# A change to a kernel

A Trainium2 kernel in Tile. Each change is traced through the code before it is run; then its result is given, and at the end why.

## The inputs

From the reference program:

~~~python
D_MODEL = 2048
BATCH = 1
SEQ = 256
DEPTH = 1
D_MIX = D_MODEL
HEAD_DIM = 128
ATT_HEADS = (D_MIX // 2) // HEAD_DIM
D_ATT = ATT_HEADS * HEAD_DIM
D_RNN = D_MIX - D_ATT
RNN_BLOCKS = 8
RNN_BLOCK = D_RNN // RNN_BLOCKS
CONV_WIDTH = 4
LRU_C = 8.0
Q_BLOCK = 128
COL_Q = 0
COL_K = COL_Q + D_ATT
COL_V = COL_K + D_ATT
COL_F = COL_V + D_ATT
COL_RX = COL_F + ATT_HEADS
COL_RG = COL_RX + D_RNN
D_IN_PROJ = COL_RG + D_RNN
N_GROUPS = 4
EXPERTS_PER_GROUP = 8
N_EXPERTS = N_GROUPS * EXPERTS_PER_GROUP
TOP_K_INNER = 2
D_EXPERT = D_MODEL // 8
D_PLE = 256
FORGET_BIAS_INIT = 2.0
EPS = 1e-6
kernel_name = "hymba_fox_rglru_hmoe_layer"
_drawn_inputs = setup_inputs
def setup_inputs(seed: int = 0) -> dict:
    key = jax.random.key(seed)
    ks = jax.random.split(key, 32)
    f32 = jnp.float32
    def nrm(k, shape, scale):
        return jax.random.normal(k, shape, f32) * scale
    def gain(k, shape):
        return 1.0 + 0.02 * jax.random.normal(k, shape, f32)
    u = jax.random.uniform(ks[12], (DEPTH, D_RNN), f32, 0.9, 0.999)
    s_lam = u ** (1.0 / LRU_C)
    lru_lambda = jnp.log(s_lam) - jnp.log1p(-s_lam)
    return {
        "x": nrm(ks[0], (BATCH, SEQ, D_MODEL), 1.0),
        "p": nrm(ks[1], (DEPTH, BATCH, SEQ, D_PLE), 1.0),
        "mix_norm": gain(ks[2], (DEPTH, D_MODEL)),
        "w_in": nrm(ks[3], (DEPTH, D_MODEL, D_IN_PROJ), D_MODEL ** -0.5),
        "b_forget": FORGET_BIAS_INIT + 0.1 * jax.random.normal(ks[4], (DEPTH, ATT_HEADS), f32),
        "q_norm": gain(ks[5], (DEPTH, HEAD_DIM)),
        "k_norm": gain(ks[6], (DEPTH, HEAD_DIM)),
        "conv_w": nrm(ks[7], (DEPTH, CONV_WIDTH, D_RNN), CONV_WIDTH ** -0.5),
        "conv_b": nrm(ks[8], (DEPTH, D_RNN), 0.02),
        "w_rec_gate": nrm(ks[9], (DEPTH, RNN_BLOCKS, RNN_BLOCK, RNN_BLOCK), RNN_BLOCK ** -0.5),
        "b_rec_gate": nrm(ks[10], (DEPTH, D_RNN), 0.02),
        "w_in_gate": nrm(ks[11], (DEPTH, RNN_BLOCKS, RNN_BLOCK, RNN_BLOCK), RNN_BLOCK ** -0.5),
        "b_in_gate": nrm(ks[13], (DEPTH, D_RNN), 0.02),
        "lru_lambda": lru_lambda,
        "w_out": nrm(ks[14], (DEPTH, D_MIX, D_MODEL), D_MIX ** -0.5),
        "ffn_norm": gain(ks[15], (DEPTH, D_MODEL)),
        "w_router_group": nrm(ks[16], (DEPTH, D_MODEL, N_GROUPS), D_MODEL ** -0.5),
        "w_router_expert": nrm(ks[17], (DEPTH, D_MODEL, N_EXPERTS), D_MODEL ** -0.5),
        "w_expert_gate": nrm(ks[18], (DEPTH, N_EXPERTS, D_MODEL, D_EXPERT), D_MODEL ** -0.5),
        "w_expert_up": nrm(ks[19], (DEPTH, N_EXPERTS, D_MODEL, D_EXPERT), D_MODEL ** -0.5),
        "w_expert_down": nrm(ks[20], (DEPTH, N_EXPERTS, D_EXPERT, D_MODEL), D_EXPERT ** -0.5),
        "ple_norm": gain(ks[21], (DEPTH, D_MODEL)),
        "w_ple_gate": nrm(ks[22], (DEPTH, D_MODEL, D_MODEL), D_MODEL ** -0.5),
        "w_ple_up": nrm(ks[23], (DEPTH, D_PLE, D_MODEL), D_PLE ** -0.5),
    }
def setup_inputs(seed=0):
    import zlib
    import numpy as np
    out = dict(_drawn_inputs(seed))
    spreads = {}
    factors = {'mix_norm': 3.762,
     'q_norm': 6.427,
     'k_norm': 6.849,
     'b_rec_gate': 8.0,
     'b_in_gate': 8.0,
     'ffn_norm': 2.916,
     'ple_norm': 8.0}
    for name, (base, spread) in spreads.items():
        noise = np.random.default_rng([zlib.crc32(name.encode()), seed]).standard_normal(out[name].shape)
        drawn = base * np.exp(spread * noise) if base else spread * noise
        out[name] = __import__('jax').numpy.asarray(drawn.astype(out[name].dtype))
    for name, factor in factors.items():
        out[name] = (out[name] * factor).astype(out[name].dtype)
    return out
~~~

## The kernel

This version passes the check below. Parts that the changes do not touch are left out, as marked.

~~~python
from collections import deque
from contextlib import ExitStack
import concourse.bass as bass
import concourse.tile as tile
from concourse import bass_utils, mybir
from concourse.bass import ds, ts
from concourse.masks import make_identity
from concourse._compat import with_exitstack
F32 = mybir.dt.float32
F32R = mybir.dt.float32r
BF16 = mybir.dt.bfloat16
I32 = mybir.dt.int32
# ... lines 13 to 15 left out
AX = mybir.AxisListType
PSUM = bass.MemoryType.PSUM
P = 128
S = 256
D = 2048
KT = D // P
NH = 8
DH = 128
NE = 32
CAP = 64
EPS = 1e-6
RING = 6
RING2 = 4
RING3 = 7
NEG = 1e30
# ... lines 31 to 44 stand in the diff
    w = mk("l1p_w")
    nc.vector.tensor_scalar(den, e, 2.0, None, ALU.add)
    nc.vector.reciprocal(den, den)
    nc.vector.tensor_tensor(z, e, den, ALU.mult)
    nc.vector.tensor_tensor(w, z, z, ALU.mult)
# ... lines 50 to 55 left out
def hymba_layer_kernel(ctx, tc, x, xT, gains, w_in, w_f, rnn_v, w_gates, qk_g, b_f, w_out,
                       w_rt, w_gu, pT, w_pu, *rest):
    nc = tc.nc
    w_dn, w_pg, out = rest[:len(BLOCKS)], rest[len(BLOCKS):-1], rest[-1]
    const = ctx.enter_context(tc.tile_pool(name="const", bufs=1))
    ring = ctx.enter_context(tc.tile_pool(name="ring", bufs=RING))
    psum1 = ExitStack()
    acc = psum1.enter_context(tc.tile_pool(name="acc", bufs=4, space=PSUM))
    tps = psum1.enter_context(tc.tile_pool(name="tps", bufs=4, space=PSUM))
    slots = deque([ring] * RING)
    def slot():
        pool = slots.popleft()
        slots.append(pool)
        return pool.tile([P, 2048], F32, tag="w", name="wchunk")
    def chunk(src):
        t = slot()[:, :src.shape[1]]
        nc.sync.dma_start(t, src)
        return t
    def bank(pool, tag):
        return pool.tile([P, 512], F32, tag=tag, name=tag)
# ... lines 76 to 87 left out
    prep = ctx.enter_context(tc.tile_pool(name="prep", bufs=4, side="right"))
# ... lines 89 to 92 left out
    wk = w1.enter_context(tc.tile_pool(name="wk", bufs=1, side="right"))
# ... lines 94 to 111 left out
    def X(kt):
# ... lines 113 to 115 left out
    ident = const.tile([P, P], F32, name="ident")
# ... lines 117 to 123 left out
    for _ in range(WARM):
        nc.tensor.matmul(warm[:, :P], ones, ones, start=True, stop=True)
    tri = const.tile([P, P], F32, name="tri")
# ... lines 127 to 134 left out
    WB = 12
    rstd = const.tile([P, 2], F32, name="rstd")
    rbc = wk.tile([P, S], F32, name="rbc")
    def load_x():
        for tb in range(2):
            nc.sync.dma_start(h[:, tb, :], x[tb * P:(tb + 1) * P, :])
        ss = wk.tile([P, 2], F32, name="ss")
        for tb in range(2):
# ... lines 143 to 145 left out
        ps = bank(tps, "t")
        for tb in range(2):
            dg = wk.tile([P, P], F32, tag="w2", name="dg", bufs=WB)
# ... lines 149 to 151 left out
    def split_unit(raw):
        uh = prep.tile([P, 512], F32R, tag="uh", name="uh")
        ul = prep.tile([P, 512], F32R, tag="ul", name="ul")
        with tc.high_priority():
            nc.scalar.activation(uh, raw, AF.Copy)
            nc.vector.tensor_tensor(ul, raw, uh.bitcast(F32), ALU.subtract)
        return uh, ul
    def proj_chT(nb, mid=None):
        ps = [bank(acc, "acc") for _ in range(2)]
# ... lines 161 to 184 left out
        ps = [bank(acc, "acc") for _ in range(2)]
# ... lines 186 to 285 left out
        ps = bank(tps, "t")
        for kt in range(KT):
# ... lines 288 to 294 left out
        ps = bank(tps, "t")
# ... lines 296 to 312 left out
        pt = bank(tps, "t")
        for tb in range(2):
# ... lines 315 to 319 left out
        for tb in range(2):
# ... lines 321 to 336 left out
        for tb in range(2):
# ... lines 338 to 342 left out
        for tb in range(2):
            nc.tensor.transpose(qk[:, tb * P:(tb + 1) * P], qn[:, tb, :], ident)
        for tb in range(2):
# ... lines 346 to 402 left out
    def w_out_steps(nh, ps, steps):
        for st in steps:
            w = chunk(w_out[nh, st])
            for j in range(2):
                k = korder[2 * st + j]
                for n in range(2):
                    uh, ul = split_unit(w[:, (2 * j + n) * 512:(2 * j + n + 1) * 512])
                    for tb in range(2):
                        o = ps[2 * tb + n]
                        c = slice(tb * P, (tb + 1) * P)
                        nc.tensor.matmul(o, mh[:, k, c], uh, start=st + j == 0, stop=False)
                        nc.tensor.matmul(o, mh[:, k, c], ul, start=False, stop=False)
                        nc.tensor.matmul(o, ml[:, k, c], uh, start=False, stop=st == 7 and j == 1)
# ... lines 416 to 418 left out
                hs = h[:, tb, (2 * nh + n) * 512:(2 * nh + n + 1) * 512]
                nc.vector.tensor_tensor(hs, hs, ps[2 * tb + n], ALU.add)
    xstack.close()
    const2 = ctx.enter_context(tc.tile_pool(name="const2", bufs=1, reuse_waits="tile"))
    rank_bc = const2.tile([P, 2, NE], F32, name="rank_bc")
# ... lines 424 to 438 stand in the diff
    iota = const2.tile([P, P], F32, name="iota")
    pos01 = const2.tile([P, 2, 2], F32, name="pos01")
    ring2 = ctx.enter_context(tc.tile_pool(name="ring2", bufs=RING2, reuse_waits="tile"))
    slots.extend([ring2] * RING2)
    ps0 = [bank(acc, "acc") for _ in range(4)]
# ... lines 444 to 448 left out
    ring3 = r3.enter_context(tc.tile_pool(name="ring3", bufs=RING3, reuse_waits="tile"))
    slots.extend([ring3] * RING3)
    rt = phase1.enter_context(tc.tile_pool(name="rt", bufs=1, side="right", reuse_waits="tile"))
    wrt = rt.tile([P, KT, 36], F32, name="wrt")
    nc.scalar.dma_start(wrt, w_rt)
    nc.gpsimd.iota(iota, [[1, P]], base=0, channel_multiplier=0, allow_small_or_imprecise_dtypes=True)
    nc.gpsimd.iota(slot_id, [[P, len(ROUNDS)]], base=0, channel_multiplier=1, allow_small_or_imprecise_dtypes=True)
    nc.gpsimd.iota(ku, [[512, NE]], base=0, channel_multiplier=0, allow_small_or_imprecise_dtypes=True)
    grp = rt.tile([P, 4, 8], F32, name="grp")
    nc.gpsimd.iota(grp, [[1, 4], [0, 8]], base=0, channel_multiplier=0, allow_small_or_imprecise_dtypes=True)
# ... lines 459 to 489 left out
        for tb in range(2):
            jk = rt.tile([P, 512], BF16, tag="rjk", name="rjk", bufs=2)
            nc.scalar.activation(jk, h[:, tb, n * 512:(n + 1) * 512], AF.Square, accum_out=ss2[:, tb, n:n + 1])
    def w_out_n(n, steps, ps):
        for st in steps:
            w = chunk(w_out[1, 4 * (n - 2) + st])
            for j in range(4):
                k = korder[4 * st + j]
                uh, ul = split_unit(w[:, j * 512:(j + 1) * 512])
# ... lines 499 to 504 left out
        for tb in range(2):
# ... lines 506 to 523 left out
        for tb in range(2):
            a = prep.tile([P, 512], F32R, tag="uh", name="hh")
            b = prep.tile([P, 512], F32R, tag="ul", name="hl")
# ... lines 527 to 538 left out
        ps = bank(acc, "acc")
        for _ in range(cnt):
            nc.tensor.matmul(ps[:, :P], ident, src, start=True, stop=True)
    lt = bank(tps, "t")
    for tb in range(2):
# ... lines 544 to 548 left out
    oh = const2.tile([P, 2, 2, NE], F32, name="oh")
    asg = const2.tile([P, 2, NE], BF16, name="asg")
# ... lines 551 to 556 left out
    gn = const2.tile([P, 2, NE], F32, name="gn")
# ... lines 558 to 560 left out
    for tb in range(2):
# ... lines 562 to 566 left out
    for tb in range(2):
# ... lines 568 to 573 left out
    cn = bank(tps, "t")
# ... lines 575 to 593 left out
    skey = const2.tile([P, 3, NE], F32, name="skey")
    rks = const2.tile([P, 2, NE], F32, name="rks")
# ... lines 596 to 598 left out
    def by_rank():
        nc.vector.scalar_tensor_tensor(skey[:, 0, :], cns, 16384.0, ku, ALU.mult, ALU.add)
        nc.vector.tensor_scalar(skey[:, 1, :], off, 511.0, None, ALU.min)
        nc.vector.tensor_tensor(skey[:, 0, :], skey[:, 0, :], skey[:, 1, :], ALU.add)
        nc.vector.tensor_copy(skey[:, 1, FIXED:], skey[:, 0, FIXED:])
        nc.vector.memset(skey[:, 1, 0:FIXED], -1.0)
        top = skey[:, 2, :]
        for k in range(4):
            v = top[:, 8 * k:8 * k + 8]
            nc.vector.max(v, skey[:, 1, :])
            if k < 3:
                nc.vector.scalar_tensor_tensor(skey[:, 1, :], skey[:, 1, :], v[:, 7:8], skey[:, 1, :], ALU.is_lt, ALU.mult)
        nc.vector.tensor_copy(ku[:, 0:FIXED], skey[:, 0, 0:FIXED])
        nc.vector.tensor_copy(ku[:, FIXED:], top[:, 0:NE - FIXED])
        nc.vector.tensor_copy(starts, ku)
# ... lines 614 to 646 stand in the diff
        for tb in range(2):
            r = rstd2[:, tb:tb + 1]
            nc.scalar.activation(wt[:, tb, 1:2], wt[:, tb, 0:1], AF.Exp, scale=r)
            nc.scalar.activation(g8[:, tb, 4:8], g8[:, tb, 0:4], AF.Exp, scale=r, accum_out=wt[:, tb, 2:3])
        nc.vector.tensor_scalar(gn, asg, -1000.0, 1000.0, ALU.mult, ALU.add)
        nc.vector.tensor_tensor(rank_bc, gn, rks, ALU.add)
    def token_weights_rest():
# ... lines 654 to 656 left out
        for tb in range(2):
            nc.vector.tensor_scalar(gm[:, tb, :], oh[:, tb, 0, :], wt[:, tb, 3:4], None, ALU.mult)
            nc.vector.scalar_tensor_tensor(gm[:, tb, :], oh[:, tb, 1, :], wt[:, tb, 4:5], gm[:, tb, :], ALU.mult, ALU.add)
            for k in range(2):
# ... lines 661 to 714 stand in the diff
            nc.vector.tensor_scalar(over[:, j, :], free, float(CAP * j), None, ALU.is_gt)
        nc.vector.tensor_reduce(fi, over, AX.XY, ALU.add)
        nc.vector.tensor_copy(overn, fi)
    def scatter_map():
        slots.remove(ring3)
        held = ring3.tile([P, 8, S], F32R, tag="w", name="held")
        scat.extend(held[:, k, :] for k in range(8))
        scat.append(scat8)
        pt = bank(p_t, "t")
# ... lines 724 to 730 stand in the diff
        yield
        for r in range(len(ROUNDS)):
            if r:
                yield
            nc.vector.tensor_scalar(scat[r], rows[:, 0, :], slot_id[:, r:r + 1], None, ALU.is_equal)
            nc.vector.scalar_tensor_tensor(scat[r], rows[:, 1, :], slot_id[:, r:r + 1], scat[r].bitcast(F32),
                                           ALU.is_equal, ALU.add)
# ... lines 738 to 741 left out
    psum1.close()
    moe = ExitStack()
    mw = moe.enter_context(tc.tile_pool(name="mw", bufs=2, side="right", reuse_waits="tile"))
    gath = ExitStack()
# ... lines 746 to 765 stand in the diff
        xsT += [pool.tile([P, 2, 512], F32, name=f"xsT{g + k}") for k in range(2 * len(keys))]
        g += 2 * len(keys)
    srt = gath.enter_context(tc.tile_pool(name="srt", bufs=1, side="right", reuse_waits="tile"))
    p_s1, p_y, p_o, p_t = [moe.enter_context(tc.tile_pool(name=n, bufs=2, space=PSUM, reuse_waits="tile"))
                           for n in ("p_s1", "p_y", "p_o", "p_t")]
    iota256 = xsT[1][:, 1, S:]
    nc.gpsimd.iota(iota256, [[1, S]], base=0, channel_multiplier=0, allow_small_or_imprecise_dtypes=True)
    sel01 = [xsp.tile([P, 512], F32R, name=f"sel01{tb}") for tb in range(2)]
    def select(half):
        if half:
            nc.vector.tensor_scalar(pos01, pos01, -float(S), None, ALU.add)
        for tb in range(2):
            sl = sel01[tb][:, half * S:(half + 1) * S]
            nc.vector.tensor_scalar(sl, iota256, pos01[:, tb, 0:1], None, ALU.is_equal)
            nc.vector.scalar_tensor_tensor(sl, iota256, pos01[:, tb, 1:2], sl.bitcast(F32), ALU.is_equal, ALU.add)
# ... lines 781 to 784 left out
    def gather(i):
        half, g = divmod(i, 8)
        ps = bank(p_t, "t") if g % 2 == 0 else bank(p_o, "o")
        cols = slice(half * S, (half + 1) * S)
        for j in range(2):
            c = slice(((2 * g + j) % 4) * P, ((2 * g + j) % 4 + 1) * P)
# ... lines 791 to 795 left out
    def evacuate(i, ps):
        half, g = divmod(i, 8)
        cols = slice(half * S, (half + 1) * S)
        for j in range(2):
            gn_ = gain_sb[:, 1, 2 * g + j:2 * g + j + 1]
            if j == 0:
# ... lines 802 to 839 stand in the diff
        return masks
    def slot_scalars(masks):
        pt = bank(p_t, "t")
        for tb, q in enumerate(masks):
            for k in range(2):
                nc.tensor.matmul(pt[:, 0:2], q[:, k, :], wr[:, tb, k, :], start=tb + k == 0, stop=tb + k == 2)
# ... lines 846 to 896 stand in the diff
        nc.scalar.activation(yh, y[:, :cn], AF.Copy)
        nc.vector.tensor_tensor(yl, y[:, :cn], yh.bitcast(F32), ALU.subtract)
        return r, yh, yl
    def scatter(o, p, *parts):
# ... lines 901 to 1023 stand in the diff
    gath.close()
    plb = moe.enter_context(tc.tile_pool(name="plb", bufs=2, side="right", reuse_waits="tile"))
    z = plb.tile([P, 2, D], F32, name="z", bufs=1)
    ss3 = plb.tile([P, 2, len(BLOCKS)], F32, name="ss3", bufs=1)
    rstd3 = plb.tile([P, 2], F32, name="rstd3", bufs=1)
    end = len(BLOCKS) - 1
    def gate_block(b):
        c0, cn = BLOCKS[b]
        th = plb.tile([P, 4, S], F32R, tag="th", name="th")
        tl = plb.tile([P, 4, S], F32R, tag="tl", name="tl")
        for a in range(0, 4, 2):
            ps = bank(p_y, "y") if b == end else bank(p_t, "t")
            for j in range(2):
                kt = c0 // P + a + j
                for tb in range(2):
                    nc.tensor.transpose(ps[:, j * S + tb * P:j * S + (tb + 1) * P], h[:, tb, kt * P:(kt + 1) * P], ident)
            for j in range(2):
                kt = c0 // P + a + j
                g = gain_sb[:, 2, kt:kt + 1]
                nc.scalar.activation(th[:, a + j, :], ps[:, j * S:(j + 1) * S], AF.Copy, scale=g)
                nc.vector.scalar_tensor_tensor(tl[:, a + j, :], ps[:, j * S:(j + 1) * S], g,
                                               th[:, a + j, :].bitcast(F32), ALU.mult, ALU.subtract)
        for tb in range(2):
            jk = plb.tile([P, 512], BF16, tag="jk", name="jk", bufs=1)
            nc.scalar.activation(jk[:, :cn], h[:, tb, c0:c0 + cn], AF.Square, accum_out=ss3[:, tb, b:b + 1])
        if b == end:
            nc.vector.tensor_reduce(rstd3, ss3, AX.X, ALU.add)
            rsqrt_mean(rstd3, rstd3, 2, D)
# ... lines 1052 to 1058 stand in the diff
        return [split_unit(w[:, j * 512:(j + 1) * 512]) for j in js]
    def gate_mm(ps, t, tb, j, unit, start, stop, cols=slice(0, 512)):
        th, tl = t
        cs = slice(tb * P, (tb + 1) * P)
        o, a, c = ps[:, :cols.stop - cols.start], unit[0][:, cols], unit[1][:, cols]
        nc.tensor.matmul(o, th[:, j, cs], a, start=start, stop=False)
        nc.tensor.matmul(o, th[:, j, cs], c, start=False, stop=False)
        nc.tensor.matmul(o, tl[:, j, cs], a, start=False, stop=stop)
    def gate_step(b, n, t, units, w, mid=None):
        pool, tag = (p_s1, "s1") if n % 2 == 0 else (p_t, "t")
        ps = [bank(pool, tag) for _ in range(2)]
# ... lines 1070 to 1078 left out
        for tb in range(2):
            zz = z[:, tb, n * 512:(n + 1) * 512]
# ... lines 1081 to 1085 left out
    def slot_split(w):
        pair = []
        for _ in range(2):
            lent.append(slots.popleft())
            pair.append(lent[-1].tile([P, 4, 512], F32R, tag="w", name="half"))
        for j in range(4):
            raw, uh, ul = w[:, j * 512:(j + 1) * 512], pair[0][:, j, :], pair[1][:, j, :]
# ... lines 1093 to 1095 left out
    def add_rows(o, b):
        c0, cn = BLOCKS[b]
        for tb in range(2):
# ... lines 1099 to 1103 left out
    for b in range(end + 1):
        o = [bank(p_o, "o") for _ in range(2)]
        for r in range(1, len(ROUNDS)):
            n = r // 2 - 1 if b > 0 and r % 2 == 0 else None
            if n is not None:
                w = gate_chunk(b - 1, n)
                units = units_of(w, range(2))
# ... lines 1111 to 1130 left out
    left = gate_step(end - 1, 3, t, units, w, last_rows)
    next(left)
# ... lines 1133 to 1135 left out
        split[n] = slot_split(late[n - 2])
    next(left)
    def post(n, tb, ps, c0, cn):
        cs = slice(n * 512 + c0, n * 512 + c0 + cn)
        zz = z[:, tb, cs]
# ... lines 1141 to 1147 stand in the diff
    for n in range(4):
        pool, tag = ((p_s1, "s1"), (p_t, "t"), (p_y, "y"), (p_o, "o"))[n]
        for tb in range(2):
            for c0, cn in (((0, 512),) if (n, tb) != (3, 1) else ((0, 256), (256, 256))):
                ps = bank(pool, tag) if c0 == 0 else bank(p_s1, "s1")
                for j in range(4):
                    gate_mm(ps, t, tb, j, split[n][j], j == 0, j == 3, slice(c0, c0 + cn))
                done = post(n, tb, ps, c0, cn)
                next(done)
                for _ in behind:
                    pass
                behind = done
    for _ in behind:
# ... lines 1161 to 1164 left out
    while ring3 in slots:
        slots.remove(ring3)
    def overflow():
        st = ExitStack()
        p_s1, p_y, p_o, p_t = [st.enter_context(tc.tile_pool(name=n, bufs=2, space=PSUM, reuse_waits="tile"))
                               for n in ("q_s1", "q_y", "q_o", "q_t")]
        mw = st.enter_context(tc.tile_pool(name="ov", bufs=2, side="right", reuse_waits="tile"))
# ... lines 1172 to 1177 left out
        first = vals[:, 1, :].rearrange("p (a e) -> p a e", a=4)
# ... lines 1179 to 1193 left out
        with tc.For_i(0, nov, 1) as i:
# ... lines 1195 to 1197 left out
            ex = nc.values_load(lsti[0:1, 0, ds(i, 1)], dve_only, min_val=0, max_val=NE - 1)
# ... lines 1199 to 1207 left out
            xs = mw.tile([P, KT, CAP], F32, tag="oxs", name="oxs", bufs=1)
            for kt in range(KT):
                pt = bank(p_t, "t")
# ... lines 1211 to 1213 left out
            pt = bank(p_t, "t")
# ... lines 1215 to 1219 left out
            pt = bank(p_t, "t")
# ... lines 1221 to 1224 left out
            s1 = bank(p_s1, "s1")
# ... lines 1226 to 1232 left out
            sg = mw.tile([P, 256], F32, tag="sg", name="osg")
            nc.scalar.activation(sg[:CAP, :], s1[:CAP, 0:256], AF.Silu, scale=sc[:CAP, 1:2])
            hid = mw.tile([P, 256], F32, tag="hid", name="ohid")
            nc.vector.scalar_tensor_tensor(hid[:CAP, :], s1[:CAP, 256:512], sc[:CAP, 2:3], sg[:CAP, :], ALU.mult, ALU.mult)
            pt = bank(p_t, "t")
# ... lines 1238 to 1259 left out
    def ple_phase():
# ... lines 1261 to 1287 left out
        for n in range(4):
            ps = [bank(p_a, "a") for _ in range(2)]
            for b, (c0, cn) in enumerate(BLOCKS):
                w = slot()[:, :4 * cn]
                nc.sync.dma_start(w, w_pg[b][n])
                for j in range(cn // P):
                    kt = c0 // P + j
                    uh, ul = split_unit(w[:, j * 512:(j + 1) * 512])
                    for tb in range(2):
                        cs = slice(tb * P, (tb + 1) * P)
                        nc.tensor.matmul(ps[tb], th[:, kt, cs], uh, start=kt == 0, stop=False)
                        nc.tensor.matmul(ps[tb], th[:, kt, cs], ul, start=False, stop=False)
                        nc.tensor.matmul(ps[tb], tl[:, kt, cs], uh, start=False, stop=kt == KT - 1)
            for tb in range(2):
# ... lines 1302 to 1308 stand in the diff
    nov = nc.values_load(overn[0:1, 0:1], min_val=0, max_val=14)
    order.close()
    with tc.If(nov > 0):
        overflow()
        ple_phase()
# ... lines 1314 to 1356 left out
def kernel(**inputs):
# ... lines 1358 to 1362 left out
    args = [
        nc.dram_tensor(k, a.shape, mybir.dt.from_np(a.dtype), kind="ExternalInput").ap()
        for k, a in arrays.items()
    ]
    args.append(nc.dram_tensor("out", (S, D), F32, kind="ExternalOutput").ap())
# ... lines 1368 to 1371 left out
~~~

## The check

Each version is built for the chip and then run in the instruction-level simulator with its race detector on. The run must end, and the outputs must be finite and agree with the reference within bounds. A version can fail by a data race, a semaphore race, a deadlock, NaN or inf, wrong values, a read of memory that it has not written, or a refusal by the build. The simulator fills memory that was never written with NaN and refuses most reads of bytes that still belong to an earlier tile. Tile gives a tile its slot at its first write; tiles of one tag take their slots in the order in which the code first writes them, while other ready work may be reordered; a deadlock over slots is found when the kernel is built.

## Change 1, to the kernel above

~~~diff
--- before.py
+++ after.py
@@ -31,14 +31,13 @@
 WARM = 12
 LIGHT = 32
 HEAVY = 4
-ROUNDS = tuple((128 * r, 64, (2 * r, 2 * r + 1)) for r in range(HEAVY // 2)) + tuple(
-    (64 * HEAVY + 32 * (j - HEAVY), LIGHT, tuple(range(j, j + 4))) for j in range(HEAVY, NE, 4))
-SLOTS = 128 * len(ROUNDS)
 BLOCKS = ((0, 512), (512, 512), (1024, 512), (1536, 512))
 FIXED = 4
-STAGE1 = tuple((CAP, (j, j + 1)) for j in range(0, FIXED + HEAVY, 2)) + tuple(
+ROUNDS = ((LIGHT, tuple(range(FIXED))),) + tuple(
+    (CAP, (j, j + 1)) for j in range(FIXED, FIXED + HEAVY, 2)) + tuple(
     (LIGHT, tuple(range(j, j + 4))) for j in range(FIXED + HEAVY, NE, 4))
-EARLY = (((3, 0),), ((2, 1), (3, 1)))
+PAIRED = tuple(range(1, 1 + HEAVY // 2))
+EARLY = (((1, 0),), ((1, 1), (0, 2)))
 def log1p_exp_neg(nc, mk, out, e):
     den = mk("l1p_den")
     z = mk("l1p_z")
@@ -424,15 +423,12 @@
     row0 = const2.tile([P, NE], F32, name="row0")
     offi = const2.tile([P, FIXED], I32, name="offi")
     ku = const2.tile([P, NE], F32, name="ku")
-    place = const2.tile([P, 3, NE], I32, name="place")
-    sorted_id = const2.tile([P, NE], I32, name="sorted_id")
     slot_id = const2.tile([P, len(ROUNDS)], F32, name="slot_id")
-    dest = const2.tile([P, 2, 2, 2], F32, name="dest")
+    dest = const2.tile([P, 2, 2], F32, name="dest")
     ids = const2.tile([P, NE], I32, name="ids")
     starts = const2.tile([P, NE], I32, name="starts")
     wr = const2.tile([P, 2, 2, 2], F32, name="wr")
     scat8 = const2.tile([P, S], F32R, name="scat8")
-    sort_t = tri.rearrange("p (a e) -> p a e", a=4)
     cap_t = rnnv.rearrange("p a b -> p (a b)").rearrange("p (a e) -> p a e", a=2)
     overn = const2.tile([P, 1], I32, name="overn")
     off = const2.tile([P, NE], F32, name="off")
@@ -614,33 +610,11 @@
         nc.vector.tensor_scalar(ids, starts, 9, 31, ALU.logical_shift_right, ALU.bitwise_and)
     def by_rank_rest():
         nc.vector.tensor_scalar(starts, starts, 511, None, ALU.bitwise_and)
-        order_, base, heavy, shift = (sort_t[:, k, :] for k in range(4))
-        row, free = cap_t[:, 0, :], cap_t[:, 1, :]
+        row, wide = cap_t[:, 0, :], FIXED + HEAVY
         nc.vector.tensor_copy(row, starts)
-        wide = FIXED + HEAVY
         for a, b, m in ((0, wide, 512 - CAP), (wide, NE, 512 - LIGHT)):
-            nc.vector.tensor_scalar(base[:, a:b], row[:, a:b], float(m), None, ALU.min)
-        nc.vector.tensor_copy(starts, base)
-        nc.vector.tensor_tensor(row, row, base, ALU.subtract)
-        nc.vector.tensor_scalar(shift, row, float(CAP - LIGHT), None, ALU.min)
-        cmp = srt.tile([P, 2, NE * FIXED], F32, tag="cmp", name="few")
-        a = cmp[:, 0, :].rearrange("p (u s) -> p u s", s=FIXED)
-        b = cmp[:, 1, :].rearrange("p (s u) -> p s u", s=FIXED)
-        nc.vector.tensor_tensor(a, ku[:, None, 0:FIXED].to_broadcast([P, NE, FIXED]),
-                                ku[:, :, None].to_broadcast([P, NE, FIXED]), ALU.is_gt)
-        nc.vector.tensor_reduce(order_, a, AX.X, ALU.add)
-        nc.vector.tensor_tensor(order_[:, FIXED:], order_[:, FIXED:], iota[:, 0:NE - FIXED], ALU.add)
-        nc.vector.tensor_tensor(b, ku[:, None, :].to_broadcast([P, FIXED, NE]),
-                                ku[:, 0:FIXED, None].to_broadcast([P, FIXED, NE]), ALU.is_gt)
-        nc.vector.tensor_reduce(order_[:, 0:FIXED], b, AX.X, ALU.add)
-        nc.vector.tensor_scalar(heavy, order_, float(HEAVY), None, ALU.is_lt)
-        nc.vector.tensor_scalar(base, order_, float(LIGHT), float(LIGHT * HEAVY), ALU.mult, ALU.min)
-        nc.vector.scalar_tensor_tensor(base, order_, float(LIGHT), base, ALU.mult, ALU.add)
-        nc.vector.tensor_scalar(free, heavy, -1.0, 1.0, ALU.mult, ALU.add)
-        nc.vector.tensor_tensor(place[:, 0, :], shift, free, ALU.mult)
-        nc.vector.tensor_copy(place[:, 1, :], base)
-        nc.vector.scalar_tensor_tensor(free, base, float(LIGHT - SLOTS), heavy, ALU.add, ALU.mult)
-        nc.vector.tensor_scalar(place[:, 2, :], free, float(SLOTS), None, ALU.add)
+            nc.vector.tensor_scalar(row[:, a:b], row[:, a:b], float(m), None, ALU.min)
+        nc.vector.tensor_copy(starts, row)
     def token_weights():
         nc.vector.tensor_tensor(wt[:, :, 0:1], me[:, :, 1:2], me[:, :, 0:1], ALU.subtract)
         nc.vector.tensor_tensor(g8[:, :, 0:4], g8[:, :, 0:4], mg[:, :, 0:1].to_broadcast([P, 2, 4]), ALU.subtract)
@@ -661,54 +635,34 @@
                 nc.vector.tensor_scalar(wr[:, tb, k, 0:1], wt[:, tb, 3 + k:4 + k], rstd2[:, tb:tb + 1], None, ALU.mult)
                 nc.vector.tensor_copy(wr[:, tb, k, 1:2], rstd2[:, tb:tb + 1])
     def by_count():
-        order_, base, heavy, shift = (sort_t[:, k, :] for k in range(4))
         cap_, free = cap_t[:, 0, :], cap_t[:, 1, :]
         wide, two = [P, NE, NE], [P, 2, NE]
-        ranks, k0 = iota[:, :NE], skey[:, 0, :]
+        k0, ord_, base = (skey[:, k, :] for k in range(3))
         cmp = srt.tile(wide, BF16, tag="cmp", name="cmp")
         ohd = srt.tile([P, 2, NE], F32, name="ohd")
-        ord1, base1, cap1 = skey[:, 1, :], skey[:, 2, :], asg[:, 0, :]
-        def dests(n, cap, start):
-            nc.vector.tensor_tensor(gn, rks, cap[:, None, :].to_broadcast(two), ALU.is_ge)
-            nc.vector.scalar_tensor_tensor(gn, gn, 4000.0, rks, ALU.mult, ALU.add)
-            nc.vector.tensor_tensor(gn, gn, start[:, None, :].to_broadcast(two), ALU.add)
-            for tb in range(2):
-                nc.vector.tensor_tensor(ohd, oh[:, tb, :, :], gn[:, tb:tb + 1, :].to_broadcast(two), ALU.mult)
-                nc.vector.tensor_reduce(dest[:, n, tb, :], ohd, AX.X, ALU.add)
         nc.vector.tensor_tensor(cmp, k0[:, None, :].to_broadcast(wide), k0[:, :, None].to_broadcast(wide), ALU.is_gt)
-        nc.vector.tensor_reduce(ord1, cmp[:, :, FIXED:], AX.X, ALU.add)
+        nc.vector.tensor_reduce(ord_, cmp[:, :, FIXED:], AX.X, ALU.add)
+        nc.vector.tensor_scalar(ord_, ord_, float(FIXED), None, ALU.add)
+        nc.vector.tensor_copy(ord_[:, 0:FIXED], iota[:, 0:FIXED])
         yield
-        nc.vector.tensor_scalar(ord1, ord1, float(FIXED), None, ALU.add)
-        nc.vector.tensor_copy(ord1[:, 0:FIXED], ranks[:, 0:FIXED])
-        nc.vector.tensor_scalar(cap1, ord1, float(FIXED + HEAVY), float(CAP - LIGHT), ALU.is_lt, ALU.mult)
-        nc.vector.tensor_scalar(free, cap1, -1.0, float(512 - LIGHT), ALU.mult, ALU.add)
+        nc.vector.tensor_scalar(cap_, ord_, float(FIXED + HEAVY), float(CAP - LIGHT), ALU.is_lt, ALU.mult)
+        nc.vector.memset(cap_[:, 0:FIXED], 0.0)
+        nc.vector.tensor_scalar(free, cap_, -1.0, float(512 - LIGHT), ALU.mult, ALU.add)
         nc.vector.tensor_tensor(row0, off, free, ALU.min)
         nc.vector.tensor_tensor(row0, off, row0, ALU.subtract)
-        nc.vector.tensor_tensor(shift, row0, cap1, ALU.min)
-        nc.vector.tensor_scalar(cap1, cap1, float(LIGHT), None, ALU.add)
-        nc.vector.tensor_scalar(base1, ord1, float(LIGHT), float(LIGHT * (FIXED + HEAVY)), ALU.mult, ALU.min)
-        nc.vector.scalar_tensor_tensor(base1, ord1, float(LIGHT), base1, ALU.mult, ALU.add)
-        nc.vector.tensor_tensor(base1, base1, row0, ALU.add)
-        dests(0, cap1, base1)
+        nc.vector.tensor_scalar(cap_, cap_, float(LIGHT), None, ALU.add)
+        nc.vector.tensor_scalar(base, ord_, float(LIGHT), float(-LIGHT * FIXED), ALU.mult, ALU.add)
+        nc.vector.tensor_scalar(base, base, 0.0, float(LIGHT * HEAVY), ALU.max, ALU.min)
+        nc.vector.scalar_tensor_tensor(base, ord_, float(LIGHT), base, ALU.mult, ALU.add)
+        nc.vector.tensor_tensor(base, base, row0, ALU.add)
         yield
-        nc.vector.tensor_reduce(order_, cmp, AX.X, ALU.add)
-        nc.vector.tensor_scalar(heavy, order_, float(HEAVY), None, ALU.is_lt)
-        nc.vector.tensor_scalar(cap_, heavy, float(CAP - LIGHT), float(LIGHT), ALU.mult, ALU.add)
-        nc.vector.tensor_scalar(base, order_, float(LIGHT), float(LIGHT * HEAVY), ALU.mult, ALU.min)
-        nc.vector.scalar_tensor_tensor(base, order_, float(LIGHT), base, ALU.mult, ALU.add)
+        nc.vector.tensor_tensor(gn, rks, cap_[:, None, :].to_broadcast(two), ALU.is_ge)
+        nc.vector.scalar_tensor_tensor(gn, gn, 4000.0, rks, ALU.mult, ALU.add)
+        nc.vector.tensor_tensor(gn, gn, base[:, None, :].to_broadcast(two), ALU.add)
+        for tb in range(2):
+            nc.vector.tensor_tensor(ohd, oh[:, tb, :, :], gn[:, tb:tb + 1, :].to_broadcast(two), ALU.mult)
+            nc.vector.tensor_reduce(dest[:, tb, :], ohd, AX.X, ALU.add)
         yield
-        nc.vector.tensor_scalar(free, heavy, -1.0, 1.0, ALU.mult, ALU.add)
-        nc.vector.tensor_tensor(shift, shift, free, ALU.mult)
-        nc.vector.tensor_tensor(base, base, row0, ALU.add)
-        nc.vector.tensor_tensor(base, base, shift, ALU.subtract)
-        dests(1, cap_, base)
-        yield
-        cmp = srt.tile(wide, BF16, tag="cmp", name="cmp")
-        nc.vector.tensor_tensor(cmp, ranks[:, :, None].to_broadcast(wide), order_[:, None, :].to_broadcast(wide), ALU.is_equal)
-        nc.vector.tensor_tensor(cmp, cmp, ranks[:, None, :].to_broadcast(wide), ALU.mult)
-        yield
-        nc.vector.tensor_reduce(free, cmp, AX.X, ALU.add)
-        nc.vector.tensor_copy(sorted_id, free)
         nc.vector.tensor_tensor(free, cns, cap_, ALU.subtract)
         over = srt.tile(wide, BF16, tag="cmp", name="over")[:, 0:4, :]
         for j in range(4):
@@ -724,7 +678,7 @@
         for k in range(2):
             for tb in range(2):
                 dg = mw.tile([P, P], F32, tag="q", name="dg")
-                nc.vector.tensor_scalar(dg, ident, dest[:, 1, tb, k:k + 1], None, ALU.mult)
+                nc.vector.tensor_scalar(dg, ident, dest[:, tb, k:k + 1], None, ALU.mult)
                 nc.tensor.matmul(pt[:, (2 * k + tb) * P:(2 * k + tb + 1) * P], ones, dg, start=True, stop=True)
         rows = srt.tile([P, 2, S], F32, tag="cmp", name="rows")
         nc.vector.tensor_copy(rows.rearrange("p a b -> p (a b)"), pt)
@@ -746,20 +700,30 @@
     xsp = gath.enter_context(tc.tile_pool(name="xsp", bufs=1, side="right", reuse_waits="tile"))
     ahead, gates, gate_pools = {}, [], []
     xsT = [xsp.tile([P, 2, 512], F32, name=f"xsT{g}") for g in range(2)]
+    def load_fixed(p, g):
+        for k in range(2):
+            nc.sync.dma_start(ahead[p, g][:, k * 1024:(k + 1) * 1024],
+                              w_gu[2 * p + k, g // 2][:, (g % 2) * 1024:(g % 2 + 1) * 1024])
     with ExitStack() as early:
         for i, keys in enumerate(EARLY):
             pool = early.enter_context(tc.tile_pool(name=f"early{i}", bufs=len(keys), side="right", reuse_waits="tile"))
             for key in keys:
                 ahead[key] = pool.tile([P, 2048], F32, tag="w", name="wchunk")
-        for q in range(4):
-            for e in range(FIXED):
-                if (e, q) not in ahead:
-                    ahead[e, q] = chunk(w_gu[e, q])
-        for src in (w_pu[0], w_pu[1], w_pg[0][0], w_pg[0][1]):
-            gates.append(chunk(src))
-            gate_pools.append(slots.pop())
-        for e, q in sum(EARLY, ()):
-            nc.sync.dma_start(ahead[e, q], w_gu[e, q])
+        keys = [(p, g) for g in range(8) for p in range(2) if (p, g) not in ahead]
+        up_at = [k for k, pool in enumerate(slots) if pool is ring2][-2:]
+        for k in range(len(slots)):
+            if k in up_at:
+                gates.append(slot())
+                slots.pop()
+                nc.sync.dma_start(gates[-1], w_pu[up_at.index(k)])
+            elif keys:
+                ahead[keys[0]] = slot()
+                load_fixed(*keys.pop(0))
+            else:
+                gates.append(chunk(w_pg[0][len(gate_pools)]))
+                gate_pools.append(slots.pop())
+        for key in sum(EARLY, ()):
+            load_fixed(*key)
     g = 2
     for i, keys in enumerate(EARLY):
         pool = gath.enter_context(tc.tile_pool(name=f"xsp{i}", bufs=1, side="right", reuse_waits="tile"))
@@ -802,38 +766,37 @@
                 nc.scalar.activation(xsT[g][:, j, cols], ps[:, j * S:(j + 1) * S], AF.Copy, scale=gn_)
             else:
                 nc.vector.tensor_scalar(xsT[g][:, j, cols], ps[:, j * S:(j + 1) * S], gn_, None, ALU.mult)
-    def engine_of(r):
-        return nc.scalar if r in (1, 3) else nc.vector
+    def engine_of(r, i):
+        return nc.scalar if r == PAIRED[0] or (r == 0 and i > 1) else nc.vector
     def offsets(r):
-        width, who = STAGE1[r]
-        eng = engine_of(r)
-        if r < FIXED // 2:
-            return [eng.value_load(offi[0:1, u:u + 1], min_val=0, max_val=CAP * (FIXED - 1)) for u in who]
-        return [eng.value_load(starts[0:1, u:u + 1], min_val=0, max_val=512 - width) for u in who]
+        width, who = ROUNDS[r]
+        if r == 0:
+            return [engine_of(r, u).value_load(offi[0:1, u:u + 1], min_val=0, max_val=CAP * (FIXED - 1)) for u in who]
+        return [engine_of(r, i).value_load(starts[0:1, u:u + 1], min_val=0, max_val=512 - width)
+                for i, u in enumerate(who)]
     def copies(r, g, offs):
-        width = STAGE1[r][0]
+        width = ROUNDS[r][0]
         xs = xsp.tile([P, 2, P], F32, tag="xs", name="xs", bufs=4)
         for i, o in enumerate(offs):
             to, src = xs[:, :, i * width:(i + 1) * width], xsT[g][:, :, ds(o, width)]
-            if engine_of(r) is nc.scalar:
+            if engine_of(r, i) is nc.scalar:
                 nc.scalar.activation(to, src, AF.Copy)
             else:
                 nc.vector.tensor_copy(to, src)
         return xs
     def stage1(r, g, xs, ws, s1):
-        width = STAGE1[r][0]
+        width = ROUNDS[r][0]
         for j in range(2):
             kt = 2 * g + j
             for i, w in enumerate(ws):
-                k = (kt % 4) * 512
-                nc.tensor.matmul(s1[i * width:(i + 1) * width, :], xs[:, j, i * width:(i + 1) * width], w[:, k:k + 512],
-                                 start=kt == 0, stop=kt == KT - 1)
+                nc.tensor.matmul(s1[i * width:(i + 1) * width, :], xs[:, j, i * width:(i + 1) * width],
+                                 w[:, j * 512:(j + 1) * 512], start=kt == 0, stop=kt == KT - 1)
     def slot_masks(r):
         masks = []
         for tb in range(2):
             q = mw.tile([P, 2, P], F32, tag="q", name="q")
             d = mw.tile([P, 2], F32, tag="d", name="d")
-            nc.gpsimd.tensor_scalar(d, dest[:, 0, tb, :], float(-P * r), None, ALU.add)
+            nc.gpsimd.tensor_scalar(d, dest[:, tb, :], float(-P * r), None, ALU.add)
             for k in range(2):
                 nc.gpsimd.tensor_scalar(q[:, k, :], iota, d[:, k:k + 1], None, ALU.is_equal)
             masks.append(q)
@@ -846,51 +809,39 @@
         sc = mw.tile([P, 2], F32, tag="sc", name="sc")
         nc.vector.tensor_copy(sc, pt[:, 0:2])
         return sc
-    store, scat = [], []
-    def hold(p):
-        if p == 0:
-            for f in range(2):
-                slots.remove(ring3)
-                store.append(ring3.tile([P, 2048], F32, tag="w", name="store")[:, :SLOTS + LIGHT])
+    store, scat = [mw.tile([P, S], F32, name="store8", bufs=1)], []
+    def hold():
+        slots.remove(ring3)
+        tile_ = ring3.tile([P, 2048], F32, tag="w", name="store")
+        store[:0] = [tile_[:, k * S:(k + 1) * S] for k in range(8)]
     def finish(r, masks):
-        width, who = STAGE1[r]
         s1 = banks.pop(r)
         sc = slot_scalars(masks)
         sg = mw.tile([P, 256], F32, tag="sg", name="sg", bufs=1)
         nc.scalar.activation(sg, s1[:, 0:256], AF.Silu, scale=sc[:, 1:2])
         yield
-        hid = mw.tile([P, 256], F32, tag="hid", name="hid")
+        hid = mw.tile([P, 256], F32, tag="hid", name="hid", bufs=1)
         nc.vector.scalar_tensor_tensor(hid, s1[:, 256:512], sc[:, 0:1], sg, ALU.mult, ALU.mult)
         pt = bank(p_t, "t")
         for f in range(2):
             nc.tensor.transpose(pt[:, f * P:(f + 1) * P], hid[:, f * P:(f + 1) * P], ident)
         yield
-        for i, u in enumerate(who):
-            at = [nc.scalar.value_load(place[0:1, k, u:u + 1], min_val=0, max_val=m)
-                  for k, m in enumerate((LIGHT, SLOTS - LIGHT, SLOTS)) if width == CAP or k == 1]
-            for f in range(2):
-                part = pt[:, f * P + i * width:f * P + (i + 1) * width]
-                if width == CAP:
-                    nc.scalar.activation(store[f][:, ds(at[1], LIGHT)], part[:, ds(at[0], LIGHT)], AF.Copy)
-                    nc.scalar.activation(store[f][:, ds(at[2], LIGHT)], part[:, LIGHT:], AF.Copy)
-                else:
-                    nc.scalar.activation(store[f][:, ds(at[0], LIGHT)], part, AF.Copy)
-            yield
+        nc.scalar.activation(store[r], pt[:, :S], AF.Copy)
     def down(r, b):
         c0, cn = BLOCKS[b]
-        first, width, who = ROUNDS[r]
+        width, who = ROUNDS[r]
         per = 1024 // cn
         y = bank(p_y, "y")
         ws = []
         for i, j in enumerate(who):
             if i % per == 0:
                 both = slot()[:, :2 * cn * min(per, len(who))].rearrange("p (i f) -> p i f", f=2 * cn)
-            ex = nc.sync.value_load(sorted_id[0:1, j:j + 1], min_val=0, max_val=NE - 1)
+            ex = nc.sync.value_load(ids[0:1, j:j + 1], min_val=0, max_val=NE - 1)
             nc.sync.dma_start(both[:, i % per, :], w_dn[b][ds(ex, 1)].rearrange("a p f -> p (a f)"))
             ws.append(both[:, i % per, :].rearrange("p (k f) -> p k f", k=2))
         for f in range(2):
             for i, w in enumerate(ws):
-                nc.tensor.matmul(y[i * width:(i + 1) * width, :cn], store[f][:, first + i * width:first + (i + 1) * width],
+                nc.tensor.matmul(y[i * width:(i + 1) * width, :cn], store[r][:, f * P + i * width:f * P + (i + 1) * width],
                                  w[:, f, :], start=f == 0, stop=f == 1)
         yh = plb.tile([P, 512], F32R, tag="yh", name="yh")[:, :cn]
         yl = plb.tile([P, 512], F32R, tag="yl", name="yl")[:, :cn]
@@ -901,123 +852,117 @@
         for i, yy in enumerate(parts):
             for tb in range(2):
                 nc.tensor.matmul(o[tb][:, :yy.shape[1]], scat[p][:, tb * P:(tb + 1) * P], yy, start=p + i == 0, stop=p + i == len(ROUNDS))
-    u, held_up = [], [None, None]
+    held_up = []
     def ple_in():
-        held_up[0] = srt.tile([P, 2 * S], F32, tag="cmp", name="pTs")
+        held_up.append(srt.tile([P, 2 * S], F32, tag="cmp", name="pTs"))
         nc.sync.dma_start(held_up[0], pT.rearrange("p a b -> p (a b)"))
-    def ple_up(n):
-        if n == 0:
-            u.extend(ring2.tile([P, 2048], F32, tag="w", name="u") for _ in range(2))
-            for _ in range(2):
-                slots.remove(ring2)
-        held_up[1] = gates[n // 2]
-        if n % 2 == 0:
-            slots.append(gate_pools[n // 2])
-        ph, pl = [t.rearrange("p (a b) -> p a b", a=2) for t in split_unit(held_up[0])]
-        units = [split_unit(held_up[1][:, (2 * (n % 2) + k) * 512:(2 * (n % 2) + k + 1) * 512]) for k in range(2)]
-        for tb in range(2):
-            ps = bank(p_o, "o")
-            cs = slice(tb * P, (tb + 1) * P)
-            for k in range(2):
-                uh, ul = units[k]
-                nc.tensor.matmul(ps, ph[:, k, cs], uh, start=k == 0, stop=False)
-                nc.tensor.matmul(ps, ph[:, k, cs], ul, start=False, stop=False)
-                nc.tensor.matmul(ps, pl[:, k, cs], uh, start=False, stop=k == 1)
-            nc.scalar.activation(u[tb][:, n * 512:(n + 1) * 512], ps, AF.Copy)
+    def u_of(n, tb):
+        return gates[n // 2][:, (2 * (n % 2) + tb) * 512:(2 * (n % 2) + tb + 1) * 512]
+    def ple_up():
+        for n in range(4):
+            ps = []
+            for tb in range(2):
+                ps.append(bank(p_o, "o"))
+                for k in range(2):
+                    nc.tensor.matmul(ps[tb], held_up[0][:, k * S + tb * P:k * S + (tb + 1) * P], u_of(n, k),
+                                     start=k == 0, stop=k == 1)
+                if tb == 0:
+                    yield
+            for tb in range(2):
+                nc.scalar.activation(u_of(n, tb), ps[tb], AF.Copy)
+            yield
     def s1_bank(r):
-        return bank(p_y, "y") if r in (2, 3) else bank(p_s1, "s1")
+        return bank(p_y, "y") if r in PAIRED else bank(p_s1, "s1")
     order.close()
     order.enter_context(tc.manual_schedule(engines={
         mybir.EngineType.SP, mybir.EngineType.PE, mybir.EngineType.DVE, mybir.EngineType.Activation}))
-    pairs = FIXED // 2
-    last = len(STAGE1) - 1
+    last = len(ROUNDS) - 1
     banks, offs, who, ws, todo = {}, {}, {}, {}, deque()
     def experts(r):
-        return [nc.sync.value_load(ids[0:1, u:u + 1], min_val=0, max_val=NE - 1) for u in STAGE1[r][1]]
-    def fetch(r, q):
-        if r < pairs:
-            return [ahead[e, q] for e in STAGE1[r][1]]
-        if q == 0:
-            who[r] = experts(r)
-        got = []
-        for e in who[r]:
-            got.append(slot())
-            nc.sync.dma_start(got[-1], w_gu[ds(e, 1), q].rearrange("a p f -> p (a f)"))
-        return got
+        return [nc.sync.value_load(ids[0:1, u:u + 1], min_val=0, max_val=NE - 1) for u in ROUNDS[r][1]]
+    def weights(r, g):
+        if r == 0:
+            return [ahead[e // 2, g][:, (e % 2) * 1024:(e % 2 + 1) * 1024] for e in range(FIXED)]
+        if g % 2 == 0:
+            if g == 0:
+                who[r] = experts(r)
+            ws[r] = []
+            for e in who[r]:
+                ws[r].append(slot())
+                nc.sync.dma_start(ws[r][-1], w_gu[ds(e, 1), g // 2].rearrange("a p f -> p (a f)"))
+        return [w[:, (g % 2) * 1024:(g % 2 + 1) * 1024] for w in ws[r]]
     def step():
         while todo and next(todo[0], todo) is todo:
             todo.popleft()
-    hold(0)
-    counts = by_count()
-    for r in range(pairs):
-        offs[r] = offsets(r)
-        banks[r] = s1_bank(r)
+    counts, up = by_count(), ple_up()
+    offs[0] = offsets(0)
+    banks[0] = s1_bank(0)
     evacuate(0, gather(0))
-    xs = [copies(r, 0, offs[r]) for r in range(pairs)]
+    xs = [copies(0, 0, offs[0])]
     for i in range(16):
         g = i % 8
-        first = pairs * (i // 8)
         if i == 8:
-            for r in range(pairs, 2 * pairs):
+            for r in PAIRED:
                 banks[r] = s1_bank(r)
         now = xs
         if i < 15:
             evacuate(i + 1, gather(i + 1))
-            ahead_of = pairs * ((i + 1) // 8)
-            xs = [copies(r, (i + 1) % 8, offs[r]) for r in range(ahead_of, ahead_of + pairs)]
+            xs = [copies(r, (i + 1) % 8, offs[r]) for r in (PAIRED if i >= 7 else (0,))]
             split_for(i + 1)
-        for r in range(first, first + pairs):
-            if g % 2 == 0:
-                ws[r] = fetch(r, g // 2)
-            stage1(r, g, now[r - first], ws[r], banks[r])
+        for k, r in enumerate(PAIRED if i >= 8 else (0,)):
+            stage1(r, g, now[k], weights(r, g), banks[r])
         if i == 0:
             by_rank()
         elif i == 1:
             by_rank_rest()
-        elif i == 2:
+        elif i == 3:
+            select(1)
+        elif i == 5:
+            for r in PAIRED:
+                offs[r] = offsets(r)
+        elif i == 8:
             token_weights()
-            select(1)
-        elif i == 3:
+        elif i == 9:
             token_weights_rest()
-        elif i < 8:
+        elif 10 <= i < 14:
             next(counts, None)
-        if i == 6:
-            for r in range(pairs, 2 * pairs):
-                offs[r] = offsets(r)
-        if i == 7:
+        if i == 13:
             todo.append(finish(0, slot_masks(0)))
-        if i == 11:
-            todo.append(finish(1, slot_masks(1)))
-        if i in (14, 15):
-            next(counts, None)
-        if i >= 8:
+        if i > 13:
             step()
-    offs[2 * pairs] = offsets(2 * pairs)
+    hold()
+    first = PAIRED[-1] + 1
+    offs[first] = offsets(first)
     parts = scatter_map()
-    for r in range(2 * pairs, last + 1):
+    for r in range(first, last + 1):
         banks[r] = s1_bank(r)
-        if r > 2 * pairs:
+        if r > first:
             todo.append(finish(r - 1, masks))
-        masks = None
+            masks = None
         for g in range(8):
-            if g % 2 == 0:
-                ws[r] = fetch(r, g // 2)
             xs = copies(r, g, offs[r])
-            stage1(r, g, xs, ws[r], banks[r])
-            if r == 2 * pairs and g in (0, 4):
-                todo.append(finish(r - 2 + g // 4, slot_masks(r - 2 + g // 4)))
+            stage1(r, g, xs, weights(r, g), banks[r])
+            if r == first and g in (0, 2):
+                masks = slot_masks(PAIRED[g // 2])
+                if g == 0:
+                    todo.append(finish(PAIRED[0], masks))
+            if r == first and g == 4:
+                todo.append(finish(PAIRED[1], masks))
+                masks = None
             step()
-            if r > 2 * pairs and g >= 3:
+            if r > first and g >= 3:
                 next(parts, None)
             if r == last - 2 and g == 0:
                 ple_in()
-            if r == last - 1 and g % 2 == 0:
-                ple_up(g // 2)
+            if r == last - 1:
+                next(up, None)
             if r < last and g == 6:
                 offs[r + 1] = offsets(r + 1)
-            if masks is None and g == {2 * pairs: 7, 2 * pairs + 1: 4}.get(r, 1):
+            if masks is None and g == {first: 7, first + 1: 4}.get(r, 1):
                 masks = slot_masks(r)
     for _ in parts:
+        pass
+    for _ in up:
         pass
     todo.append(finish(last, masks))
     step()
@@ -1052,7 +997,7 @@
         return th, tl
     def gate_chunk(b, n):
         if b == 0 and n < 2:
-            slots.append(gate_pools[2 + n])
+            slots.append(gate_pools[n])
             return gates[2 + n]
         return chunk(w_pg[b][n])
     def units_of(w, js):
@@ -1141,7 +1086,7 @@
         nc.vector.tensor_tensor(zz, zz, ps[:, :cn], ALU.add)
         nc.scalar.activation(zz, zz, AF.Sigmoid, scale=rstd3[:, tb:tb + 1])
         yield
-        nc.vector.tensor_tensor(zz, zz, u[tb][:, cs], ALU.mult)
+        nc.vector.tensor_tensor(zz, zz, u_of(n, tb)[:, c0:c0 + cn], ALU.mult)
         nc.vector.tensor_tensor(zz, zz, h[:, tb, cs], ALU.add)
         nc.sync.dma_start(out[tb * P:(tb + 1) * P, cs], zz)
     behind = iter(())
@@ -1302,7 +1247,7 @@
                 cs = slice(n * 512, (n + 1) * 512)
                 sg = ple.tile([P, 512], F32, tag="psg", name="psg", bufs=2)
                 nc.scalar.activation(sg, ps[tb], AF.Sigmoid, scale=rstd3[:, tb:tb + 1])
-                nc.vector.tensor_tensor(sg, sg, u[tb][:, cs], ALU.mult)
+                nc.vector.tensor_tensor(sg, sg, u_of(n, tb), ALU.mult)
                 nc.vector.tensor_tensor(sg, sg, h[:, tb, cs], ALU.add)
                 (nc.sync if n == 3 else nc.scalar).dma_start(out[tb * P:(tb + 1) * P, cs], sg)
         st.close()
~~~

### Trace

1. Hunks in order.
 - Constants: `STAGE1` goes. `ROUNDS` becomes (32, 0..3), (64, (4,5)), (64, (6,7)), then six light rounds. `EARLY` keys become (pair, g).
 - const2: `place`, `sorted_id` and `sort_t` go; `dest` becomes [P,2,2].
 - `by_rank_rest` only clamps `starts`. `by_count` computes one order, one `cap_`, one `dest`.
 - Early loads: half chunks per pair in `ahead`; `w_pu` goes to two ring2 slots.
 - `engine_of`, `offsets`, `copies`, `stage1`, `finish`, `down`: `store[r]` is [P,256]; `store8` sits in mw; `hid` has bufs=1.
 - `ple_up`: a generator of plain F32 matmuls that overwrites `gates` with u.
 - Main loop: round 0 in trips 0–7, `PAIRED` in 8–15, the rest from r=3. `gate_pools[n]` and `u_of` replace the old forms.

2. Round numbering. 1+2+6 = 9 rounds, `last` = 8. `scat` has 8 slices plus `scat8`; `store` has 8 slices plus `store8`. Both cover r=0..8.

3. Do slot numbers agree with stage-1 rows? `base = ord*32-128`, clamped to 0..128, plus `32*ord`. ord 0→0, 3→96, 4→0+128=128, 5→192, 6→256, 7→96+224=320, 8→128+256=384, 31→128+992=1120. Round starts 128r are 0, 128, 256, 384 ... 1024, and rows `i*width` match. The largest slot is 1151 = 9·128−1.

4. Does `ord_` match `ids`? `by_rank` sorts non-fixed keys in descending order behind the four fixed ones. `ord_` counts larger non-fixed keys, adds 4, and overwrites the fixed entries with iota 0..3. Keys are below 2^24, so they are exact. `ids` is `(key>>9)&31`, the expert at that rank, so `down` reading `ids[j]` fetches the expert whose rows occupy rank j.

5. Clamped starts. Heavy: `cap_`=32 before LIGHT is added, `free` = 480−32 = 448 = 512−CAP. Light: 480. Both equal the clamps in `by_rank_rest`. The excess `row0` is added to `base`, so a token's row is its sorted position minus the clamped start. Fixed entries get 480, and `offi` may be loaded up to 192; a 32-wide read then ends at 224, inside half 0. How `offi` is computed is left out.

6. Scratch lifetimes. `skey[:,1]` and `skey[:,2]` become `ord_` and `base` after `by_rank` copied `top` to `ku` at trip 0. `token_weights` writes and reads `gn` at trip 8, before `by_count` overwrites it at trip 12. `asg` is no longer overwritten. `row` and `cap_` share `cap_t[:,0]`, with `row` finished at trip 1. No clash.

7. Is `dest` ready for `slot_masks(0)`? `counts` yields three times: trip 10 gives `ord_`, 11 `base`, 12 `dest`, 13 `over` and the end. `slot_masks(0)` stands after the trip-13 call, and `wr` came at trip 9.

8. Early keys. (0..7 × 2) minus 3 early = 13 keys. The deque holds 6+4+7 = 17: 13 keys + 2 `w_pu` + 2 `w_pg`. Each `slot()` puts its pool last, and `slots.pop()` removes exactly that one, so index k stays aligned. Could `w_pg` enter `gates` before `w_pu`? Only if a ring2 position lies beyond the thirteenth key. The number of rotations before this is partly left out. With 8 `w_out_steps` chunks on 10 entries, then 8 `w_out_n` chunks on 17, the deque is r2,r2,r3×7,r2,r2,r×6; `up_at` = [9,10], `w_pg` at 15 and 16. On that count the order is right; the omitted calls keep it from being certain.

9. Weight layout. `w_gu[e,q]` holds four kt of 512 columns. `load_fixed` takes half g%2 of q=g//2, that is kt 2g and 2g+1, and `w[:, j*512:...]` reads them. The dynamic path slices the same half.

10. Overlay of early space. `xsT2,3` lie on early0, (1,0), read by PE at trip 0; `evacuate(2)` is at trip 1. `xsT4..7` lie on early1, (1,1) and (0,2), read at trips 1 and 2; `evacuate(4)` is at trip 3, behind `stage1` of trip 2 in PE order. No circular wait.

11. `select(1)` moved to trip 3. It reads `iota256` in `xsT[1][:,1,S:]`, overwritten by `evacuate(9)` at trip 8, and `gather(8)` needs its result at trip 7. In time.

12. `copies`: `xs` bufs=4. Trips 8–14 hold 2 now + 2 next = 4. `offs` for `PAIRED` load at trip 5, first used at trip 7. `engine_of(r,i)` gives `offsets` and `copies` the same engine per index: for r=0 u equals i.

13. PSUM. Round 0 uses `p_s1`; rounds 1 and 2 both `p_y` slots; round 3 the second `p_s1`. Four 32-row outputs have separate quadrants; the Trainium skill's PSUM page makes the `first_mm` zero region bank × quadrant, so each `start` clears only its own quadrant.

14. `store[r]` before `hold`? At trip 14 `finish(0)` does scalars and Silu, at 15 `hid` and transposes. The store write is its third part, at r=3 g=0, after `hold()` prepended eight slices. `store[0]` is then the ring3 slice, not `store8`. `hid` with one buffer: `step` advances one `finish` at a time, so the transposes precede the next `hid`. One KiB saved pays for `store8`.

15. Could the store tile deadlock in ring3? `hold` drops one entry before the r=3 fetches; the old stage-1 weight tiles there are read by earlier PE matmuls, none waiting for `store`. ACT's wait therefore ends.

16. Masks, tag q bufs=2. r=3: `slot_masks(1)` at g=0 is consumed the same step; `slot_masks(2)` at g=2 is consumed at g=4, then None; at g=7 round 3's. `masks` is assigned at r=3 g=0 before any read. At r=4 g=3 the dg tiles follow `finish(3)`, which used its masks at g=0.

17. `rows` against `pTs` (tag cmp, one slot). `parts` needs 10 calls: r=4 and r=5, five each. `ple_in` is at r=6 g=0, after the last reader of `rows`.

18. `ple_up` in place: both `ps[0]` and `ps[1]` read `u_of(n,0)` and `u_of(n,1)` before the two activations overwrite them. Eight yields match g=0..7 of r=7. The layout `(2*(n%2)+k)*512` is the former one, and F32 operands agree with `held_up`. Two `p_o` banks are free after the gathers.

19. `gate_pools` now has only two entries; `gate_chunk` uses index n<2, and `gates[2+n]` are `w_pg`. `post` slices `c0:c0+cn` within n's 512. `down`: `store[r][:, f*128+i*width]` matches the transposed `pt`.

20. Overflow. `cap_` by expert stays in `cap_t[:,0]` and `free = cns - cap_` counts the fixed experts at 32. The body that builds the overflow list is left out.

21. No printed line gives a fault. The riskiest new access is overwriting `w_pu` with u in `ple_up`; closed by `nc.scalar.activation(u_of(n, tb), ps[tb], AF.Copy)` standing after both banks' matmuls. What remains open is the ring rotation of step 8 and omitted uses of removed names. The forecast is a pass.

Verdict before the run: it passes the check (chance of passing: 80 in 100).

### Result

The version passed the check. It also gave the right result on a Trainium2 chip.

## Why change 1 passed

A near version deadlocked:

~~~text
DeadlockException: Deadlock detected!
Tile u_4016 (needed by I-4017, InstDMACopy from kernel.py::720) is waiting for a slot of tag 'w' of pool 'ring2' (bufs=4); all of that tag's slots are held by wchunk_3998, wchunk_4001, wchunk_4004, wchunk_4007.
If the tiles on a line above must be live at the same time, raise bufs= for their tag or give some of them another tag.
  line 1312, in kernel: with tile.TileContext(nc) as tc:
~~~

From that version to this one:

~~~diff
--- before.py
+++ after.py
@@ -710,16 +710,17 @@
             for key in keys:
                 ahead[key] = pool.tile([P, 2048], F32, tag="w", name="wchunk")
-        for g in range(8):
-            for p in range(2):
-                if (p, g) not in ahead:
-                    ahead[p, g] = slot()
-                    load_fixed(p, g)
-        for src in (w_pu[0], w_pu[1]):
-            slots.remove(ring2)
-            gates.append(ring2.tile([P, 2048], F32, tag="w", name="u"))
-            nc.sync.dma_start(gates[-1], src)
-        for src in (w_pg[0][0], w_pg[0][1]):
-            gates.append(chunk(src))
-            gate_pools.append(slots.pop())
+        keys = [(p, g) for g in range(8) for p in range(2) if (p, g) not in ahead]
+        up_at = [k for k, pool in enumerate(slots) if pool is ring2][-2:]
+        for k in range(len(slots)):
+            if k in up_at:
+                gates.append(slot())
+                slots.pop()
+                nc.sync.dma_start(gates[-1], w_pu[up_at.index(k)])
+            elif keys:
+                ahead[keys[0]] = slot()
+                load_fixed(*keys.pop(0))
+            else:
+                gates.append(chunk(w_pg[0][len(gate_pools)]))
+                gate_pools.append(slots.pop())
         for key in sum(EARLY, ()):
             load_fixed(*key)
~~~

The weak point is the prefetch before stage 1. Its key tiles stay live until stage 1 reads them, and its `w_pu` and `w_pg` tiles longer, so no pool may be asked for more than it has slots. `for k in range(len(slots))` visits 17 entries once: 13 half-pair chunks, two `w_pu`, two `w_pg`. At each of the last two `ring2` turns `gates.append(slot())` with `slots.pop()` spends that turn on `w_pu`, so `ring2` gives four tiles, two keys and two `w_pu`, for `bufs=4`.

The near version made all 13 key tiles first, then `ring2.tile([P, 2048], F32, tag="w", name="u")`. The message names the wait: `u_4016` needs a slot held by `wchunk_3998`, `wchunk_4001`, `wchunk_4004` and `wchunk_4007`. Their spacing of three fits one tile plus the two DMAs of `load_fixed`, so they are prefetched weights.

The closing link is likely: a holder is freed only after stage 1, whose first trip also reads `ahead[1, 0]`. That key is in `EARLY`, and its load follows the `u` load on the SP queue. `slots.remove(ring2)` only shortens the deque; it frees no slot. The deciding rule, tiles live together must fit `bufs`, comes from the message.

The trace in hindsight. The forecast was right. Step 8 decided it, but only in part: it checked that `slots.pop()` keeps the deque aligned and never asked whether a live tile could hold the slot that `w_pu` needs.

Its false words are "the deque is r2,r2,r3×7,r2,r2,r×6". Counting back three ids per key from `u_4016`, the first of 13 keys is 3977, so the four holders are keys 7 to 10, counted from 0: `ring2` stands at positions 7, 8, 9 and 10. `up_at` = [9,10] and `w_pg` at 15 and 16 still come out. That count rested on left-out calls, as the step said; the pass settles its doubt about the `gates` order. Step 20 leaned on an overflow body that is not printed.

To carry over. When prefetched tiles stay live in rotating pools, count the tiles each pool must give before its first reader runs, against `bufs`, and check which loads the first reader needs that are issued after the waiting one.
